# A change to a kernel

A Trainium2 kernel in Tile. Each change is traced through the code before it is run; then its result is given, and at the end why.

## The inputs

From the reference program:

~~~python
D_MODEL = 1024
BATCH = 1
SEQ = 512
DEPTH = 1
DEC_BATCH = 8
DEC_SEQ = 16
PAST_LEN = 1024
CHUNK = 64
Q_BLOCK = 128
RET_HEADS = 4
RET_KEY_DIM = 128
RET_VAL_DIM = 256
FOX_HEADS = 8
FOX_HEAD_DIM = 64
D_FF = 2816
PLE_DIM = 256
N_BRANCH = 2
ROPE_BASE = 10000.0
EPS = 1e-6
RET_QK_W = RET_HEADS * RET_KEY_DIM
RET_V_W = RET_HEADS * RET_VAL_DIM
FOX_W = FOX_HEADS * FOX_HEAD_DIM
IN_SIZES = (RET_QK_W, RET_QK_W, RET_V_W, RET_V_W, FOX_W, FOX_W, FOX_W, FOX_HEADS, N_BRANCH * D_MODEL)
IN_COLS = RET_QK_W * 2 + RET_V_W * 2 + FOX_W * 3 + FOX_HEADS + N_BRANCH * D_MODEL
kernel_name = "hybrid_retention_fox_streaming_step"
_drawn_inputs = setup_inputs
def setup_inputs(seed: int = 0) -> dict:
    key = jax.random.key(seed)
    ks = jax.random.split(key, 32)
    f32 = jnp.float32
    def nrm(k, shape, scale):
        return jax.random.normal(k, shape, f32) * scale
    def gain(k, shape):
        return 1.0 + 0.05 * jax.random.normal(k, shape, f32)
    return {
        'x_prompt': nrm(ks[0], (BATCH, SEQ, D_MODEL), 1.0),
        'x_sample': nrm(ks[1], (DEC_BATCH, DEC_SEQ, D_MODEL), 1.0),
        'p_prompt': nrm(ks[2], (DEPTH, BATCH, SEQ, PLE_DIM), 1.0),
        'p_sample': nrm(ks[3], (DEPTH, DEC_BATCH, DEC_SEQ, PLE_DIM), 1.0),
        'state_ret': nrm(ks[4], (DEPTH, DEC_BATCH, RET_HEADS, RET_KEY_DIM, RET_VAL_DIM), 0.1),
        'cache_fox_k': nrm(ks[5], (DEPTH, DEC_BATCH, PAST_LEN, FOX_HEADS, FOX_HEAD_DIM), 1.0),
        'cache_fox_v': nrm(ks[6], (DEPTH, DEC_BATCH, PAST_LEN, FOX_HEADS, FOX_HEAD_DIM), 1.0),
        'cache_fox_logf': jax.nn.log_sigmoid(2.0 + jax.random.normal(ks[7], (DEPTH, DEC_BATCH, PAST_LEN, FOX_HEADS), f32)),
        'norm_ffn1_g': gain(ks[8], (DEPTH, D_MODEL)),
        'ffn1_w_in': nrm(ks[9], (DEPTH, D_MODEL, 2 * D_FF), D_MODEL ** -0.5),
        'ffn1_w_out': nrm(ks[10], (DEPTH, D_FF, D_MODEL), D_FF ** -0.5),
        'norm_mix_g': gain(ks[11], (DEPTH, D_MODEL)),
        'w_in_mix': nrm(ks[12], (DEPTH, D_MODEL, IN_COLS), D_MODEL ** -0.5),
        'b_forget': 1.0 + 0.1 * jax.random.normal(ks[13], (DEPTH, FOX_HEADS), f32),
        'q_norm_g': gain(ks[14], (DEPTH, FOX_HEAD_DIM)),
        'k_norm_g': gain(ks[15], (DEPTH, FOX_HEAD_DIM)),
        'w_br_ret': nrm(ks[16], (DEPTH, RET_V_W, D_MODEL), RET_V_W ** -0.5),
        'w_br_fox': nrm(ks[17], (DEPTH, FOX_W, D_MODEL), FOX_W ** -0.5),
        'w_out': nrm(ks[18], (DEPTH, D_MODEL, D_MODEL), D_MODEL ** -0.5),
        'norm_ffn2_g': gain(ks[19], (DEPTH, D_MODEL)),
        'ffn2_w_in': nrm(ks[20], (DEPTH, D_MODEL, 2 * D_FF), D_MODEL ** -0.5),
        'ffn2_w_out': nrm(ks[21], (DEPTH, D_FF, D_MODEL), D_FF ** -0.5),
        'norm_ple_g': gain(ks[22], (DEPTH, D_MODEL)),
        'w_ple': nrm(ks[23], (DEPTH, PLE_DIM, D_MODEL), PLE_DIM ** -0.5),
        'w_ple_gate': nrm(ks[24], (DEPTH, D_MODEL, D_MODEL), D_MODEL ** -0.5),
    }
def setup_inputs(seed=0):
    import zlib
    import numpy as np
    out = dict(_drawn_inputs(seed))
    spreads = {}
    factors = {'cache_fox_logf': 3.866, 'q_norm_g': 6.945, 'norm_ffn2_g': 3.352, 'norm_ple_g': 148.66}
    for name, (base, spread) in spreads.items():
        noise = np.random.default_rng([zlib.crc32(name.encode()), seed]).standard_normal(out[name].shape)
        drawn = base * np.exp(spread * noise) if base else spread * noise
        out[name] = __import__('jax').numpy.asarray(drawn.astype(out[name].dtype))
    for name, factor in factors.items():
        out[name] = (out[name] * factor).astype(out[name].dtype)
    return out
~~~

## The kernel

This version passes the check below. Parts that the changes do not touch are left out, as marked.

~~~python
import heapq
from contextlib import ExitStack
import numpy as np
import concourse.bass as bass
import concourse.tile as tile
from concourse import mybir
from concourse._compat import with_exitstack
F32 = mybir.dt.float32
F32R = mybir.dt.float32r
I32 = mybir.dt.int32
AF = mybir.ActivationFunctionType
ALU = mybir.AluOpType
AX = mybir.AxisListType
PSUM = bass.MemoryType.PSUM
DRAM = bass.MemoryType.DRAM
P = 128
D = 1024
KC = D // P
S = 512
NB = 8
L = 16
T = S + NB * L
TB = T // P
H2 = T // 2
HALVES = (slice(0, H2), slice(H2, T))
PAST = 1024
RH, DK, DV = 4, 128, 256
FH, FD = 8, 64
DFF = 2816
NF = DFF // P
F_GROUPS = (4, 4, 3)
PLE = 256
EPS = 1e-6
NEG = -1.0e30
CHUNK = 64
ROPE_BASE = 10000.0
FSCALE = FD ** -0.5
O_RQ, O_RK, O_RV, O_RG = 0, 512, 1024, 2048
O_FQ, O_FK, O_FV, O_ZG = 3072, 3584, 4096, 4616
LEAD = 30.0
FILL_P0, FILL_P1, FILL_S, FILL_R, FILL_B = 1.6, 1.6, 10.0, 3.0, 8.0
SM = {}
# ... lines 43 to 49 left out
SM_COLS = _at
def _gammas():
    return 1.0 - 2.0 ** (-5.0 - np.arange(RH, dtype=np.float64))
def shape_constants():
# ... lines 54 to 60 left out
    def put(name, a):
        lo, hi = SM[name]
        sm[: a.shape[0], lo:hi] = a
# ... lines 64 to 75 left out
    scale = DK ** -0.5
# ... lines 77 to 97 left out
    pos = np.concatenate([np.arange(S), PAST + np.tile(np.arange(L), NB)]).astype(f32)
# ... lines 99 to 112 left out
def kernel_body(
    ctx: ExitStack, tc: tile.TileContext,
    x_prompt, x_sample, p_prompt, p_sample, state_ret, cache_k, cache_v, cache_logf,
    norm_ffn1_g, ffn1_w_in, ffn1_w_out, norm_mix_g, w_in_mix, b_forget, q_norm_g, k_norm_g,
    w_br_ret, w_br_fox, w_out, norm_ffn2_g, ffn2_w_in, ffn2_w_out, norm_ple_g, w_ple, w_ple_gate,
    c_small, c_rmask, c_smask, c_gq, c_rope, c_sel,
    y_prompt, y_sample, o_state_p, o_fk_p, o_fv_p, o_lf_p, o_state_s, o_fk_s, o_fv_s, o_lf_s,
):
    nc = tc.nc
    gam = [float(v) for v in _gammas()]
    const = ctx.enter_context(tc.tile_pool(name="const", bufs=1))
    wp = ctx.enter_context(tc.tile_pool(name="wp", bufs=1))
    bp = ctx.enter_context(tc.tile_pool(name="bp", bufs=1))
    tp = ctx.enter_context(tc.tile_pool(name="tp", bufs=1))
    pp = ctx.enter_context(tc.tile_pool(name="pp", bufs=1, space=PSUM))
    dp = ctx.enter_context(tc.tile_pool(name="dp", bufs=1, space=DRAM))
    NBLK, NKV, NATT, NTMP, NRAW, NW, NTINY = 28, 12, 8, 10, 3, 4, 24
    uid = [0]
    def nm(base):
        uid[0] += 1
        return f"{base}_{uid[0]}"
    slots = {"blk": NBLK, "kv": NKV, "att": NATT}
    def blk(shape=(P, T), dt=F32, tag="blk"):
        n = 1
        for s in shape[1:]:
            n *= s
        assert n <= T
        return bp.tile(list(shape), dt, tag=tag, name=nm(tag), bufs=slots[tag])
    def tmp(shape=(P, H2), dt=F32):
        return bp.tile(list(shape), dt, tag="tmp", name=nm("tmp"), bufs=NTMP)
    def tiny(n):
        return tp.tile([P, n], F32, tag=f"tiny{8 if n <= 8 else 40}", name=nm("ty"), bufs=NTINY if n <= 8 else 12)
    def bank(tag="pa"):
        return pp.tile([P, 512], F32, tag=tag, name=nm(tag), bufs=6 if tag == "pa" else 2)
    def pair(tag="pa"):
        return [bank(tag), bank(tag)]
    clock, issued = [0.0], []
    def tick(inst, us):
        clock[0] += us
        if not issued or clock[0] - issued[-1][0] > 1.0:
            issued.append((clock[0], inst.ins.name))
    def mm(out, lhsT, rhs, start, stop, **kw):
        n = 1
        for d in rhs.shape[1:]:
            n *= d
        i = nc.tensor.matmul(out, lhsT, rhs, start=start, stop=stop, **kw)
        tick(i, max(n, 256) / 2400.0 if rhs.dtype == F32R else n / 600.0)
    def load(out, in_, lead=LEAD, queue=None):
        i = (queue or nc.sync).dma_start(out, in_)
        at = clock[0] - lead
        name = next((nm_ for c, nm_ in reversed(issued) if c <= at), None)
        if name is not None:
            tc.add_manual_dep(i.ins, name, mybir.DependencyInfo(mybir.DependencyClass.NoSync, mybir.DependencyReason.SCHED_ONLY), reason="no tile taken too soon")
    sm = const.tile([P, SM_COLS], F32, name="sm")
    nc.scalar.dma_start(sm[:, :P], c_small[:, :P])
    cs = {k: sm[:, lo:hi] for k, (lo, hi) in SM.items()}
    ident = cs["ident"]
    ones = const.tile([P, P], F32, name="ones")
    nc.vector.memset(ones, 1.0)
    def transpose(out, in_):
        tick(nc.tensor.transpose(out, in_, ident[: in_.shape[0], : in_.shape[0]]), 0.11)
    gains = const.tile([P, 4, KC], F32, name="gains")
    gain_src = (norm_ffn1_g, norm_mix_g, norm_ffn2_g, norm_ple_g)
    def load_gain(n):
        nc.scalar.dma_start(gains[:, n, :], gain_src[n][0].rearrange("(c p) -> p c", p=P))
    load_gain(0)
    def raw_unit(src, kc, n):
        r = wp.tile([P, kc, n], F32, tag="raw", name=nm("raw"), bufs=NRAW)
        nc.sync.dma_start(r, src.rearrange("(c p) n -> p c n", p=P))
        return r
    def split_w(raw):
        kc, n = raw.shape[1], raw.shape[2]
        hi = wp.tile([P, kc, n], F32R, tag="wh", name=nm("wh"), bufs=NW)
        lo = wp.tile([P, kc, n], F32R, tag="wl", name=nm("wl"), bufs=NW)
        nc.scalar.copy(hi, raw)
        nc.vector.tensor_tensor(lo, raw, hi, op=ALU.subtract)
        return hi, lo
    def split_x(hi, lo, src):
        nc.scalar.copy(hi, src)
        nc.vector.tensor_tensor(lo, src, hi, op=ALU.subtract)
    def gemm_t(ps, w, xs, k0=0, first=True, last=True):
        wh, wl = w
        kc = wh.shape[1]
        for k in range(kc):
            xh, xl = xs[k0 + k]
            for n, (a, b) in enumerate(((wh, xh), (wh, xl), (wl, xh))):
                for hf in range(2):
                    mm(ps[hf][:, :H2], a[:, k, :], b[:, HALVES[hf]],
                       first and k == 0 and n == 0, last and k == kc - 1 and n == 2)
    def gemm_n(out, w, xs, t, k0=0, first=True, last=True):
        wh, wl = w
        kc = wh.shape[1]
        tok = slice(t * P, (t + 1) * P)
        for k in range(kc):
            xh, xl = xs[k0 + k]
            for n, (a, b) in enumerate(((xh, wh), (xh, wl), (xl, wh))):
                mm(out, a[:, tok], b[:, k, :], first and k == 0 and n == 0, last and k == kc - 1 and n == 2)
    def parts(ts):
        out = []
        for t in ts:
            hi, lo = blk(dt=F32R), blk(dt=F32R)
            split_x(hi, lo, t)
            out.append((hi, lo))
        return out
    def rsqrt_mean(src, n, inv):
        v, y, a = tiny(n), tiny(n), tiny(n)
        nc.vector.tensor_scalar(v, src, inv, EPS, op0=ALU.mult, op1=ALU.add)
        yi = y.bitcast(I32)
        nc.vector.tensor_scalar(yi, v.bitcast(I32), 1, None, op0=ALU.logical_shift_right)
        nc.vector.tensor_scalar(yi, yi, -1.0, float(0x5F3759DF), op0=ALU.mult, op1=ALU.add)
        for _ in range(3):
            nc.vector.tensor_tensor(a, y, y, op=ALU.mult)
            nc.vector.scalar_tensor_tensor(a, a, -0.5, v, op0=ALU.mult, op1=ALU.mult)
            nc.vector.scalar_tensor_tensor(y, a, 1.5, y, op0=ALU.add, op1=ALU.mult)
        return y
    def spread(rt):
        b0, b1 = bank(), bank()
        for t in range(TB):
            dst = b0[:, t * P:(t + 1) * P] if t < 4 else b1[:, :P]
            mm(dst, rt[:, t:t + 1].to_broadcast([P, P]), ident, True, True)
        return b0, b1
    def norm(x, n, want_rows=True):
        xs = []
        acc = blk()
        for c in range(KC):
            g = gains[:, n, c:c + 1]
            hi, lo = blk(dt=F32R), blk(dt=F32R)
            nc.scalar.activation(hi, x[c], AF.Copy, scale=g)
            nc.vector.scalar_tensor_tensor(lo, x[c], g, hi, op0=ALU.mult, op1=ALU.subtract)
            xs.append((hi, lo))
            if c == 0:
                nc.scalar.activation(acc, x[c], AF.Square)
            else:
                sq = blk()
                nc.scalar.activation(sq, x[c], AF.Square)
                nc.vector.tensor_tensor(acc, acc, sq, op=ALU.add)
        ps = bank()
        for t in range(TB):
            mm(ps[:, t:t + 1], acc[:, t * P:(t + 1) * P], ones[:, 0:1], True, True)
        rt = rsqrt_mean(ps[:, :TB], TB, 1.0 / D)
        rtok = const.tile([P, TB], F32, name=nm("rtok"))
        nc.vector.tensor_copy(rtok, rt)
        rb = None
        if want_rows:
            b0, b1 = spread(rtok)
            rb = blk()
            nc.scalar.copy(rb[:, :S], b0)
            nc.scalar.copy(rb[:, S:], b1[:, :P])
        return xs, rtok, rb
    def ffn(x, n, w_in, w_o, ahead=()):
        xs, _, rb = norm(x, n)
        pair0 = 0
        for npair in F_GROUPS:
            acts = []
            for pr in range(pair0, pair0 + npair):
                raws = ahead if pr == 0 and ahead else [raw_unit(w_in[:, off + pr * 256: off + (pr + 1) * 256], KC, 256) for off in (0, DFF)]
                for f in range(2):
                    psg, psu = pair(), pair()
                    gemm_t(psg, split_w(raws[0][:, :, f * P:(f + 1) * P]), xs)
                    gemm_t(psu, split_w(raws[1][:, :, f * P:(f + 1) * P]), xs)
                    na = len(acts)
                    ah, al = (blk(dt=F32R, tag="kv" if na < 6 else "att" if na < 10 else "blk") for _ in range(2))
                    for hf, sl in enumerate(HALVES):
                        g, a = tmp(), tmp()
                        nc.vector.tensor_tensor(g, psg[hf][:, :H2], rb[:, sl], op=ALU.mult)
                        nc.scalar.activation(g, g, AF.Silu)
                        nc.vector.tensor_tensor(a, g, psu[hf][:, :H2], op=ALU.mult)
                        split_x(ah[:, sl], al[:, sl], a)
                    acts.append((ah, al))
            for op in range(KC // 2):
                raws = []
                for u in range(2):
                    r0 = (2 * pair0 + u * npair) * P
                    raws.append(raw_unit(w_o[r0:r0 + npair * P, op * 256:(op + 1) * 256], npair, 256))
                for o in range(2):
                    ps = pair()
                    for u in range(2):
                        gemm_t(ps, split_w(raws[u][:, :, o * P:(o + 1) * P]), acts, u * npair, u == 0, u == 1)
                    xc = x[2 * op + o]
                    for hf, sl in enumerate(HALVES):
                        t = tmp()
                        nc.vector.scalar_tensor_tensor(t, ps[hf][:, :H2], 0.5, rb[:, sl], op0=ALU.mult, op1=ALU.mult)
                        nc.vector.tensor_tensor(xc[:, sl], xc[:, sl], t, op=ALU.add)
            pair0 += npair
    def token_rows(pr, sa):
        p2 = pr.rearrange("b s d -> (b s) d")
        s2 = sa.rearrange("b s d -> (b s) d")
        return [p2[t * P:(t + 1) * P, :] if t < 4 else s2 for t in range(TB)]
    xsrc = token_rows(x_prompt, x_sample)
    x, xins, ahead = [], [], []
    with tc.manual_schedule(engines={mybir.EngineType.SP}):
        for q in range(KC // 2):
            cols = slice(q * 256, (q + 1) * 256)
            xin = []
            for t in range(0, TB, 2):
                xi = blk([P, 2, 256])
                if t < 4:
                    nc.sync.dma_start(xi, x_prompt[0, t * P:(t + 2) * P, cols].rearrange("(t p) d -> p t d", p=P))
                else:
                    nc.sync.dma_start(xi[:, 0, :], xsrc[4][:, cols])
                xin += [xi[:, 0, :], xi[:, 1, :]]
            xins.append(xin)
            if q < 2:
                ahead.append(raw_unit(ffn1_w_in[0][:, q * DFF:q * DFF + 256], KC, 256))
    for q in range(KC // 2):
        for c in range(2):
            xc = blk()
            b0, b1 = bank(), bank()
            for t in range(TB):
                dst = b0[:, t * P:(t + 1) * P] if t < 4 else b1[:, :P]
                transpose(dst, xins[q][t][:, c * P:(c + 1) * P])
            nc.vector.tensor_copy(xc[:, :S], b0)
            nc.scalar.copy(xc[:, S:], b1[:, :P])
            x.append(xc)
    ffn(x, 0, ffn1_w_in[0], ffn1_w_out[0], ahead)
    nc.scalar.dma_start(sm[:, P:], c_small[:, P:])
    for n in (1, 2, 3):
        load_gain(n)
    xs, rtok, rb = norm(x, 1)
    spill = dp.tile([KC, P, T], F32, name="spill")
    for c in range(KC):
        nc.sync.dma_start(spill[c], x[c])
    wm = w_in_mix[0]
    deferred = []
    def defer(us, thunk):
        uid[0] += 1
        heapq.heappush(deferred, (clock[0] + us, uid[0], thunk))
    def pump(everything=False):
        while deferred and (everything or deferred[0][0] <= clock[0]):
            heapq.heappop(deferred)[2]()
    zdram = dp.tile([32, P, T], F32, name="zdram")
    vdram = dp.tile([RH, P, TB, DV], F32, name="vdram")
    ple = dp.tile([4, P, TB, 256], F32, name="ple")
    retd = dp.tile([2 * RH, P, T], F32, name="retd")
    Z_RQ, Z_RK, Z_RG, Z_G1, Z_G0 = 0, 4, 8, 16, 24
    class Unit:
        def __init__(self, kind, col, n, take, done=None):
            self.kind, self.col, self.n, self.take, self.done = kind, col, n, take, done
            self.w = [None, None]
        def load(self):
            self.raw = raw_unit(wm[:, self.col:self.col + self.n], KC, self.n)
        def split(self, i):
            self.w[i] = split_w(self.raw[:, :, i * P:(i + 1) * P] if self.kind == "t" else self.raw[:, i * 4:(i + 1) * 4, :])
    def run_units(units):
        units[0].load()
        units[0].split(0)
        if units[0].kind == "n":
            units[0].split(1)
        if len(units) > 1:
            units[1].load()
        for n, u in enumerate(units):
            if n + 2 < len(units):
                units[n + 2].load()
            nxt = units[n + 1] if n + 1 < len(units) else None
            if u.kind == "t":
                for o in range(2):
                    wh, wl = u.w[o]
                    for hf, sl in enumerate(HALVES):
                        ps = bank("pg")
                        for k in range(KC):
                            xh, xl = xs[k]
                            for m, (a, b) in enumerate(((wh, xh), (wh, xl), (wl, xh))):
                                mm(ps[:, :H2], a[:, k, :], b[:, sl], k == 0 and m == 0, k == KC - 1 and m == 2)
                            if k % 2 == 1:
                                yield
                            if hf == 0 and k == 3:
                                if o == 0:
                                    u.split(1)
                                elif nxt:
                                    nxt.split(0)
                            if hf == 1 and k == 3 and o == 1 and nxt and nxt.kind == "n":
                                nxt.split(1)
                        u.take(ps, o, hf)
            else:
                for t in range(TB):
                    ps = bank("pg")
                    for h in range(2):
                        gemm_n(ps[:, :u.n], u.w[h], xs, t, 4 * h, h == 0, h == 1)
                        if t == 1 and h == 0 and nxt:
                            nxt.split(0)
                        if t == 3 and h == 0 and nxt and nxt.kind == "n":
                            nxt.split(1)
                        yield
                    u.take(ps, t)
            if u.done:
                u.done()
            u.w = u.raw = None
    def spill_t(n0):
        z = [None]
        def take(ps, o, hf):
            if hf == 0:
                z[0] = bp.tile([P, T], F32, tag="zt", name=nm("zt"), bufs=2)
            sl = HALVES[hf]
            nc.vector.tensor_tensor(z[0][:, sl], ps[:, :H2], rb[:, sl], op=ALU.mult)
            if hf == 1:
                nc.sync.dma_start(zdram[n0 + o], z[0])
        return take
    def spill_v(hd):
        def take(ps, t):
            z = tmp([P, DV])
            nc.scalar.activation(z, ps[:, :DV], AF.Copy, scale=rtok[:, t:t + 1])
            nc.sync.dma_start(vdram[hd, :, t, :], z)
        return take
    gq_row = const.tile([P, FD], F32, name="gq_row")
    nc.sync.dma_start(gq_row, q_norm_g.to_broadcast([P, FD]))
    gk_row = const.tile([P, FD], F32, name="gk_row")
    nc.sync.dma_start(gk_row, k_norm_g.to_broadcast([P, FD]))
    bf_row = const.tile([P, FH], F32, name="bf_row")
    nc.sync.dma_start(bf_row, b_forget.to_broadcast([P, FH]))
    NZ = TB * FH
    v_p = [[None] * 4 for _ in range(2)]
# ... lines 424 to 426 left out
    ofv_s = o_fv_s.rearrange("z b s h d -> (z b s) (h d)")
    ofk_s = o_fk_s.rearrange("z b s h d -> (z b s) (h d)")
    zt = const.tile([P, TB, FH], F32, name="zt")
    lf = const.tile([P, NZ], F32, name="lf")
    c8 = const.tile([P, NZ], F32, name="c8")
    c8n = const.tile([P, NZ], F32, name="c8n")
    cn = const.tile([P, FH], F32, name="cn")
    def v_take(hu):
        def take(ps, t):
            r = rtok[:, t:t + 1]
            hsl = slice(hu * 256, (hu + 1) * 256)
            if t < 4:
                if t % 2 == 0:
                    vt = blk([P, 2, 256], tag="kv")
                    v_p[hu][t], v_p[hu][t + 1] = vt[:, 0, :], vt[:, 1, :]
                dst = v_p[hu][t]
            else:
                dst = vnew[:, hsl]
            nc.scalar.activation(dst, ps[:, :256], AF.Copy, scale=r)
            nc.sync.dma_start(ofv_p[t * P:(t + 1) * P, hsl] if t < 4 else ofv_s[:, hsl], dst)
            if hu == 1:
                nc.vector.scalar_tensor_tensor(zt[:, t, :], ps[:, 256:256 + FH], r, bf_row, op0=ALU.mult, op1=ALU.add)
        return take
    def forget_gates():
        z2 = zt.rearrange("p t h -> p (t h)")
        ax, e, u, l1, w = (tiny(NZ) for _ in range(5))
        nc.vector.scalar_tensor_tensor(ax, z2, -1.0, z2, op0=ALU.mult, op1=ALU.max)
        nc.scalar.activation(e, ax, AF.Exp, scale=-1.0)
        nc.vector.tensor_scalar(u, e, 1.0, None, op0=ALU.add)
        nc.scalar.activation(l1, u, AF.Ln)
        nc.vector.tensor_scalar(w, u, -1.0, None, op0=ALU.add)
        nc.vector.tensor_tensor(w, e, w, op=ALU.subtract)
        nc.vector.reciprocal(u, u)
        nc.vector.tensor_tensor(w, w, u, op=ALU.mult)
        nc.vector.tensor_tensor(l1, l1, w, op=ALU.add)
        nc.vector.tensor_scalar(ax, z2, 0.0, None, op0=ALU.min)
        nc.vector.tensor_tensor(lf, ax, l1, op=ALU.subtract)
        nc.sync.dma_start(o_lf_p[0, 0].rearrange("(t p) h -> p t h", p=P), lf[:, :4 * FH].rearrange("p (t h) -> p t h", h=FH))
        nc.sync.dma_start(o_lf_s[0].rearrange("b l h -> (b l) h"), lf[:, 4 * FH:])
        defer(4.0, forget_sums)
    def forget_sums():
        psc = bank()
        for t in range(4):
            for t2 in range(t + 1):
                mm(psc[:, t * FH:(t + 1) * FH], cs["triu"] if t2 == t else ones, lf[:, t2 * FH:(t2 + 1) * FH], t2 == 0, t2 == t)
        mm(psc[:, 4 * FH:NZ], cs["trib"], lf[:, 4 * FH:], True, True)
        nc.vector.tensor_scalar(c8, psc[:, :NZ], 1.0 / FSCALE, None, op0=ALU.mult)
        nc.vector.tensor_scalar(c8n, psc[:, :NZ], -1.0 / FSCALE, None, op0=ALU.mult)
        nc.vector.tensor_copy(cn, psc[:, 4 * FH:NZ])
        defer(3.0, sample_sums)
# ... lines 477 to 481 left out
    qk_out = {}
    def att(dt=F32, shape=(P, 512)):
        return blk(shape, dt, tag="att")
    class QK:
        def __init__(self, hu, is_q):
            self.hu, self.is_q = hu, is_q
            self.fs = []
        def take(self, ps, t):
            if t == 0:
                self.ms = tiny(4 * TB)
            f, sq = tmp([P, 256]), tmp([P, 256])
            nc.scalar.activation(f, ps[:, :256], AF.Copy, scale=rtok[:, t:t + 1])
            nc.scalar.activation(sq, f, AF.Square)
            nc.vector.tensor_reduce(self.ms[:, 4 * t:4 * t + 4], sq.rearrange("p (h d) -> p h d", d=FD), axis=AX.X, op=ALU.add)
            self.fs.append(f)
        def done(self):
            self.rs = rsqrt_mean(self.ms, 4 * TB, 1.0 / FD)
            self.stages = []
            for t in (4, 0, 1, 2, 3):
                defer(1.0 + 0.7 * ((t + 1) % TB), lambda t=t: self.scale(t))
        def scale(self, t):
            hu, is_q, f = self.hu, self.is_q, self.fs[t]
            f3 = f.rearrange("p (h d) -> p h d", d=FD)
# ... lines 505 to 507 left out
            hsl = slice(hu * 256, (hu + 1) * 256)
            if not is_q:
                nc.sync.dma_start(ofk_p[t * P:(t + 1) * P, hsl] if t < 4 else ofk_s[:, hsl], f)
            if t < 4:
                st = att(shape=(P, 4, P))
                nc.vector.memset(st[:, :, FD:], 0.0)
                nc.scalar.copy(st[:, :, :FD], f3)
                cc = (c8 if is_q else c8n)[:, t * FH + hu * 4:t * FH + hu * 4 + 4]
                one_at, c_at = (FD + 1, FD) if is_q else (FD, FD + 1)
                nc.vector.tensor_copy(st[:, :, c_at:c_at + 1], cc.unsqueeze(2))
                nc.vector.memset(st[:, :, one_at:one_at + 1], 1.0)
                self.stages.append(st)
                if t == 3:
                    qk_out[hu, is_q] = [blk([P, 512], tag="kv") for _ in range(4)]
                    for h in range(4):
                        defer(2.0 + 0.5 * h, lambda h=h: self.flip(h))
            else:
                defer(2.0, self.flip_sample)
        def flip(self, h):
            out = qk_out[self.hu, self.is_q][h]
            pt = bank()
            for t in range(4):
                transpose(pt[:, t * P:(t + 1) * P], self.stages[t][:, h, :])
            if h % 2 == 0:
                nc.vector.tensor_copy(out, pt)
            else:
                nc.scalar.copy(out, pt)
        def flip_sample(self):
            pt = bank()
            for pr in range(2):
                transpose(pt[:, pr * P:(pr + 1) * P], self.fs[4][:, pr * P:(pr + 1) * P])
            if self.is_q:
                for h2 in range(2):
                    rows = slice(h2 * FD, (h2 + 1) * FD)
                    nc.vector.tensor_copy(qbd[self.hu][rows, :, :, h2, :],
                                          pt[rows, :256].rearrange("p (r b l) -> p r b l", r=2, b=NB))
            else:
                nc.vector.tensor_copy(knew[:, self.hu * 2:self.hu * 2 + 2, :], pt[:, :256].rearrange("p (r t) -> p r t", r=2))
    suft, sel = [], []
    def cache_sums():
        clf = att(shape=(P, NB, 8, FH))
        load(clf.rearrange("p b j h -> p b (j h)"), cache_logf[0].rearrange("b (p j) h -> p b (j h)", j=8))
        suf = att(shape=(P, 8, NB, FH))
        nc.vector.memset(suf[:, 7], 0.0)
        for j in range(6, -1, -1):
            nc.vector.tensor_tensor(suf[:, j], suf[:, j + 1], clf[:, :, j + 1, :], op=ALU.add)
        tot = tmp([P, NB, FH])
        nc.vector.tensor_tensor(tot, suf[:, 0], clf[:, :, 0, :], op=ALU.add)
        for s in range(2):
            sr, sf = att(shape=(P, 4, P)), blk([P, 4, P], F32R)
            load(sr.rearrange("p b m -> p (b m)"), c_sel[:, s * 512:(s + 1) * 512])
            nc.vector.tensor_copy(sf, sr)
            sel.append(sf)
        def second():
            pso = bank()
            mm(pso[:, :64], cs["tris"], tot.rearrange("p b h -> p (b h)"), True, True)
            s3 = suf.rearrange("p j b h -> p j (b h)")
            nc.vector.tensor_tensor(s3, s3, pso[:, :64].unsqueeze(1).to_broadcast([P, 8, 64]), op=ALU.add)
            defer(3.0, third)
        def third():
            for s in range(2):
                pt = bank()
                for j in range(4):
                    transpose(pt[:64, j * P:(j + 1) * P], suf[:, 4 * s + j].rearrange("p b h -> p (b h)"))
                both = blk([P, 512], F32R)
                nc.scalar.activation(both[:64, :], pt[:64, :], AF.Copy, scale=1.0 / FSCALE)
                nc.vector.scalar_tensor_tensor(both[64:, :], pt[:64, :], 1.0 / FSCALE, both[:64, :], op0=ALU.mult, op1=ALU.subtract)
                suft.append(both)
        defer(6.0, second)
    cnq = const.tile([P, NB], F32, name="cnq")
    cnt = const.tile([FH, P], F32, name="cnt")
    snew = const.tile([P, NB, L], F32, name="snew")
    mnew = const.tile([P, NB], F32, name="mnew")
    def sample_sums():
        cnl = tmp([P, FH, L])
        nc.vector.tensor_tensor(cnl, cn.unsqueeze(2).to_broadcast([P, FH, L]),
                                cs["lmask"].unsqueeze(1).to_broadcast([P, FH, L]), op=ALU.mult)
        def second():
            pcn = bank()
            mm(pcn[:, :NB], cnl.rearrange("p h l -> p (h l)"), cs["bsel"], True, True)
            transpose(pcn[:FH, P:2 * P], c8n[:, 4 * FH:NZ])
            nc.vector.tensor_copy(cnq, pcn[:, :NB])
            nc.vector.tensor_copy(cnt, pcn[:FH, P:2 * P])
        defer(2.0, second)
    def qof(pr, b):
        return qbd[pr // 2][:, pr % 2, b, :, :].rearrange("p h l -> p (h l)")
    def sample_new():
        ps = bank()
        mm(ps[:, :P], cs["sel8"][:FH, :], cnt, True, False, skip_group_check=True)
        for b in range(NB):
            for pr in range(4):
                mm(ps[pr * 32:(pr + 1) * 32, b * L:(b + 1) * L], qof(pr, b), knew[:, pr, b * L:(b + 1) * L],
                   False, b == NB - 1, skip_group_check=True)
        nc.vector.tensor_tensor(snew, ps[:, :P].rearrange("p (b l) -> p b l", b=NB),
                                cs["cmask"].unsqueeze(1).to_broadcast([P, NB, L]), op=ALU.add)
        nc.vector.tensor_reduce(mnew, snew, axis=AX.X, op=ALU.max)
# ... lines 604 to 607 left out
        ps = bank()
# ... lines 609 to 615 left out
        def normed():
            nc.vector.reciprocal(rc, sm_)
            nc.vector.tensor_scalar(pe[:, :n], pe[:, :n], rc, None, op0=ALU.mult)
            defer(1.5, flipped)
        def flipped():
            pt = bank()
            for j in range(i + 1):
                transpose(pt[:, j * P:(j + 1) * P], pe[:, j * P:(j + 1) * P])
            pts = att()
            nc.scalar.copy(pts[:, :n], pt[:, :n])
            defer(1.5, lambda: values(pts))
        def values(pts):
            pr, h2 = h // 2, h % 2
            if h2 == 0 and i == 0:
                pair_bank[0] = bank()
            po = pair_bank[0]
            for j in range(i + 1):
                mm(po[h2 * FD:(h2 + 1) * FD, i * P:n], v_p[hu][j][:, h * FD:(h + 1) * FD],
                   pts[:, j * P:(j + 1) * P], j == 0, j == i, skip_group_check=True)
            if h2 == 1 and i == 3:
                fox[hu * 2 + pr] = blk()
                nc.vector.tensor_copy(fox[hu * 2 + pr][:, :S], po)
        defer(2.0, normed)
    fox_s = const.tile([P, 4, P], F32, name="fox_s")
    class Sample:
        def __init__(self, b):
            self.b = b
        def loads(self):
            self.k, self.v = [], []
            src = [c[0, self.b].rearrange("(p j) h d -> p j (h d)", j=8) for c in (cache_k, cache_v)]
            for to, rows, js in ((self.k, src[0], (0, 4)), (self.k, src[0], (4, 8)), (self.v, src[1], (0, 4)), (self.v, src[1], (4, 8))):
                for j in range(*js):
                    t = blk([P, 512], tag="kv")
                    load(t, rows[:, j, :], 60.0, nc.gpsimd)
                    to.append(t)
# ... lines 651 to 665 left out
            def scores():
                mm(self.ps[s][pr * 32:(pr + 1) * 32, :], qof(pr, self.b), kts, False, True, skip_group_check=True)
                if pr == 3:
                    nc.vector.tensor_reduce(self.mx[:, s:s + 1], self.ps[s], axis=AX.X, op=ALU.max)
                    if s == 1:
                        self.softmax()
# ... lines 672 to 701 left out
        def values(self, s, pts, n):
            for j in range(n):
                for pr in range(4):
                    rhs = (self.v[4 * s + j] if s < 2 else vnew)[:, pr * P:(pr + 1) * P]
                    mm(self.po[pr * 32:(pr + 1) * 32, :P], pts[:, j * P + pr * 32:j * P + (pr + 1) * 32], rhs,
                       s == 0 and j == 0, s == 2, skip_group_check=True)
            if s == 2:
                om = tmp([P, P])
                nc.vector.scalar_tensor_tensor(om, self.po[:, :P], self.rc, cs["bd"], op0=ALU.mult, op1=ALU.mult)
                defer(1.5, lambda: self.fold(om))
        def fold(self, om):
            pf = bank()
            mm(pf[:, :64], om, cs["fold"], True, True)
            b = self.b
            nc.vector.tensor_copy(fox_s[:, :, b * L:(b + 1) * L], pf[:, :64].rearrange("p (r l) -> p r l", r=4))
    class Retention:
        def __init__(self, hd):
            self.hd = hd
        def loads(self):
            hd, half = self.hd, DK // 2
            self.z = []
            for n in (Z_RK + hd, Z_RQ + hd):
                r, w = blk(tag="kv"), blk(tag="kv")
                load(r, zdram[n], 40.0, nc.gpsimd)
                load(w[:half, :], zdram[n, half:, :], 40.0, nc.gpsimd)
                load(w[half:, :], zdram[n, :half, :], 40.0, nc.gpsimd)
                self.z.append((r, w))
            self.mask = blk([P, S], tag="att")
            load(self.mask, c_rmask[hd], 40.0, nc.gpsimd)
# ... lines 731 to 743 left out
        def rotate(self, n):
            r, w = self.z[n]
            nc.vector.tensor_tensor(r, r, tab[0], op=ALU.mult)
            nc.vector.tensor_tensor(w, w, tab[1], op=ALU.mult)
            nc.vector.tensor_tensor(r, r, w, op=ALU.add)
# ... lines 749 to 779 left out
        def sizes(self):
            pm = bank()
            for t in range(TB):
                for dvb in range(2):
                    mm(pm[:, t:t + 1], self.o[dvb][1][:, t * P:(t + 1) * P], ones[:, 0:1], dvb == 0, dvb == 1)
            self.ro = rsqrt_mean(pm[:, :TB], TB, 1.0 / DV)
        def flip(self):
            hd, kr = self.hd, self.z[0][0]
            pk, pk2 = bank(), bank()
            for t in range(TB):
                transpose(pk[:, t * P:(t + 1) * P] if t < 4 else pk2[:, :P], kr[:, t * P:(t + 1) * P])
            self.kd = att(shape=(P, 4, P))
            for t in range(4):
                nc.vector.tensor_scalar(self.kd[:, t, :], pk[:, t * P:(t + 1) * P], cs["kd"][:, hd * 4 + t:hd * 4 + t + 1], None, op0=ALU.mult)
            self.kbs = [att(shape=(P, 4, P)) for _ in range(2)]
            for bb in range(NB):
                nc.vector.tensor_scalar(self.kbs[bb // 4][:, bb % 4, :], pk2[:, :P], cs["ksd"][:, hd * NB + bb:hd * NB + bb + 1], None, op0=ALU.mult)
        def gate(self, dvb):
            g = blk()
            load(g, zdram[Z_RG + 2 * self.hd + dvb])
            nc.scalar.activation(g, g, AF.Silu)
            o = self.o[dvb][0]
            nc.vector.tensor_tensor(o, o, g, op=ALU.mult)
        def finish(self):
            s0, s1 = spread(self.ro)
            for dvb in range(2):
                o = self.o[dvb][0]
                nc.vector.tensor_tensor(o[:, :S], o[:, :S], s0, op=ALU.mult)
                nc.vector.tensor_tensor(o[:, S:], o[:, S:], s1[:, :P], op=ALU.mult)
                nc.sync.dma_start(retd[2 * self.hd + dvb], o)
# ... lines 810 to 826 left out
    def unit_v(hu):
        return Unit("n", O_FV + hu * 256, 256 + (FH if hu else 0), v_take(hu), forget_gates if hu else (lambda: ready.add("v0")))
    def unit_qk(hu, q):
        u = qk[hu, q]
        return Unit("n", (O_FQ if q else O_FK) + hu * 256, 256, u.take, lambda: (u.done(), ready.add((hu, q))))
    def units_t(n0, col, count):
        return [Unit("t", col + n * P, 256, spill_t(n0 + n)) for n in range(0, count, 2)]
    units = [unit_v(1), unit_qk(0, True), unit_qk(0, False), unit_v(0), unit_qk(1, True), unit_qk(1, False)]
    units += units_t(Z_RQ, O_RQ, RH) + units_t(Z_RK, O_RK, RH)
    units += [Unit("n", O_RV + hd * DV, DV, spill_v(hd)) for hd in range(RH)]
    units[-1].done = lambda: ready.add("rv")
    units += units_t(Z_RG, O_RG, 8)
    units[-1].done = lambda: ready.add("rg")
    units += units_t(Z_G1, O_ZG + D, 8) + units_t(Z_G0, O_ZG, 8)
    feed = run_units(units)
    def fill(us):
        end = clock[0] + us
        while clock[0] < end:
            if next(feed, feed) is feed:
                clock[0] = end
            pump()
    def until(what):
        while what not in ready:
            next(feed)
            pump()
    def drain():
        for _ in feed:
            pump()
# ... lines 855 to 857 left out
    for hu in (0, 1):
        if hu == 1:
            until((1, False))
            fill(8.0)
        for h in range(4):
# ... lines 863 to 876 left out
    fill(FILL_B)
    pump(True)
    for pr in range(4):
        nc.vector.tensor_copy(fox[pr][:, S:], fox_s[:, pr, :])
    tab = []
    for n in range(2):
        r = blk()
        load(r, c_rope[n])
        tab.append(r)
    gqt, smt = blk([P, RH, P]), blk([P, RH, P])
    load(gqt, c_gq)
# ... lines 888 to 903 left out
    drain()
    pump(True)
    def fetch(n):
        z = blk()
        load(z, zdram[n])
        return z
    def embed():
        pT = [blk(), blk()]
        for t, src in enumerate(token_rows(p_prompt[0], p_sample[0])):
            pi = tmp([P, PLE])
            load(pi, src)
            pt = bank()
            for c in range(2):
                transpose(pt[:, c * P:(c + 1) * P], pi[:, c * P:(c + 1) * P])
            for c in range(2):
                nc.vector.tensor_copy(pT[c][:, t * P:(t + 1) * P], pt[:, c * P:(c + 1) * P])
        p_x = parts(pT)
        for q in range(4):
            pw = split_w(raw_unit(w_ple[0][:, q * 256:(q + 1) * 256], 2, 256))
            for t in range(TB):
                ps = bank("pg")
                gemm_n(ps[:, :256], pw, p_x, t)
                r = tmp([P, 256])
                nc.scalar.copy(r, ps[:, :256])
                nc.sync.dma_start(ple[q, :, t, :], r)
    fox_x = parts(fox)
    embed()
    ys = []
    for br, w, zn, kc in ((1, w_br_fox[0], Z_G1, 4), (0, w_br_ret[0], Z_G0, KC)):
        if br:
            bx = fox_x
        else:
            ret = []
            for n in range(KC):
                o = blk()
                load(o, retd[n])
                ret.append(o)
            bx = parts(ret)
        for op in range(KC // 2):
            raw = raw_unit(w[:, op * 256:(op + 1) * 256], kc, 256)
            for o in range(2):
                g = fetch(zn + 2 * op + o)
                nc.scalar.activation(g, g, AF.Sigmoid)
                ps = pair("pa")
                gemm_t(ps, split_w(raw[:, :, o * P:(o + 1) * P]), bx)
                for hf, sl in enumerate(HALVES):
                    nc.vector.tensor_tensor(g[:, sl], g[:, sl], ps[hf][:, :H2], op=ALU.mult)
                if br:
                    ys.append(g)
                else:
                    y = ys[2 * op + o]
                    nc.vector.tensor_tensor(y, y, g, op=ALU.add)
    x = []
    for c in range(KC):
        xc = blk()
        load(xc, spill[c])
        x.append(xc)
    y_x = parts(ys)
    for op in range(KC // 2):
        raw = raw_unit(w_out[0][:, op * 256:(op + 1) * 256], KC, 256)
        for o in range(2):
            ps = pair("pa")
            gemm_t(ps, split_w(raw[:, :, o * P:(o + 1) * P]), y_x)
            xc = x[2 * op + o]
            for hf, sl in enumerate(HALVES):
                nc.vector.tensor_tensor(xc[:, sl], xc[:, sl], ps[hf][:, :H2], op=ALU.add)
    ffn(x, 2, ffn2_w_in[0], ffn2_w_out[0])
    xs, rtok, _ = norm(x, 3, False)
    yrows = token_rows(y_prompt, y_sample)
    for q in range(4):
        cols = slice(q * 256, (q + 1) * 256)
        graw = raw_unit(w_ple_gate[0][:, cols], KC, 256)
        gw = [split_w(graw[:, u * 4:(u + 1) * 4, :]) for u in range(2)]
        for t in range(TB):
            pl, g = tmp([P, 256]), tmp([P, 256])
            load(pl, ple[q, :, t, :])
            ps = bank()
            for u in range(2):
                gemm_n(ps[:, :256], gw[u], xs, t, 4 * u, u == 0, u == 1)
            nc.scalar.activation(g, ps[:, :256], AF.Sigmoid, scale=rtok[:, t:t + 1])
            nc.vector.tensor_tensor(g, g, pl, op=ALU.mult)
            px = bank()
            for c in range(2):
                transpose(px[:, c * P:(c + 1) * P], x[2 * q + c][:, t * P:(t + 1) * P])
            nc.vector.tensor_tensor(g, g, px[:, :256], op=ALU.add)
            nc.sync.dma_start(yrows[t][:, cols], g)
_INS = [
    "x_prompt", "x_sample", "p_prompt", "p_sample", "state_ret", "cache_fox_k", "cache_fox_v", "cache_fox_logf",
    "norm_ffn1_g", "ffn1_w_in", "ffn1_w_out", "norm_mix_g", "w_in_mix", "b_forget", "q_norm_g", "k_norm_g",
    "w_br_ret", "w_br_fox", "w_out", "norm_ffn2_g", "ffn2_w_in", "ffn2_w_out", "norm_ple_g", "w_ple", "w_ple_gate",
]
_OUTS = [
    (1, S, D), (NB, L, D), (1, 1, RH, DK, DV), (1, 1, S, FH, FD), (1, 1, S, FH, FD), (1, 1, S, FH),
    (1, NB, RH, DK, DV), (1, NB, L, FH, FD), (1, NB, L, FH, FD), (1, NB, L, FH),
]
def kernel(**inputs):
    import concourse.bacc as _bacc
    from concourse.bass_utils import run_bass_kernel_spmd as _run
    nc = _bacc.Bacc("TRN2", target_bir_lowering=False, num_devices=1)
    arrays, args = {}, []
    given = {name: np.ascontiguousarray(inputs[name]) for name in _INS}
    given.update(shape_constants())
    for name, a in given.items():
        arrays[f"in_{name}_dram"] = a
        args.append(nc.dram_tensor(f"in_{name}_dram", a.shape, mybir.dt.from_np(a.dtype), kind="ExternalInput").ap())
    for i, shape in enumerate(_OUTS):
        args.append(nc.dram_tensor(f"out_{i}_dram", shape, F32, kind="ExternalOutput").ap())
    with tile.TileContext(nc, schedule_with_timeline_sim=True) as tc:
        kernel_body(tc, *args)
    r = _run(nc, [arrays], core_ids=[0])
    return tuple(r.results[0][f"out_{i}_dram"] for i in range(len(_OUTS)))
~~~

## The check

Each version is built for the chip and then run in the instruction-level simulator with its race detector on. The run must end, and the outputs must be finite and agree with the reference within bounds. A version can fail by a data race, a semaphore race, a deadlock, NaN or inf, wrong values, a read of memory that it has not written, or a refusal by the build. The simulator fills memory that was never written with NaN and refuses most reads of bytes that still belong to an earlier tile. Tile gives a tile its slot at its first write; tiles of one tag take their slots in the order in which the code first writes them, while other ready work may be reordered; a deadlock over slots is found when the kernel is built.

## Change 1, to the kernel above

~~~diff
--- before.py
+++ after.py
@@ -207,10 +207,10 @@
             xh, xl = xs[k0 + k]
             for n, (a, b) in enumerate(((xh, wh), (xh, wl), (xl, wh))):
                 mm(out, a[:, tok], b[:, k, :], first and k == 0 and n == 0, last and k == kc - 1 and n == 2)
-    def parts(ts):
+    def parts(ts, tags=("blk", "blk")):
         out = []
         for t in ts:
-            hi, lo = blk(dt=F32R), blk(dt=F32R)
+            hi, lo = (blk(dt=F32R, tag=tag) for tag in tags)
             split_x(hi, lo, t)
             out.append((hi, lo))
         return out
@@ -231,45 +231,53 @@
             dst = b0[:, t * P:(t + 1) * P] if t < 4 else b1[:, :P]
             mm(dst, rt[:, t:t + 1].to_broadcast([P, P]), ident, True, True)
         return b0, b1
-    def norm(x, n, want_rows=True):
-        xs = []
-        acc = blk()
-        for c in range(KC):
-            g = gains[:, n, c:c + 1]
+    class Norm:
+        def __init__(self, n):
+            self.n, self.xs, self.squares = n, [], []
+        def add(self, xc):
+            c = len(self.xs)
+            g = gains[:, self.n, c:c + 1]
             hi, lo = blk(dt=F32R), blk(dt=F32R)
-            nc.scalar.activation(hi, x[c], AF.Copy, scale=g)
-            nc.vector.scalar_tensor_tensor(lo, x[c], g, hi, op0=ALU.mult, op1=ALU.subtract)
-            xs.append((hi, lo))
-            if c == 0:
-                nc.scalar.activation(acc, x[c], AF.Square)
+            nc.scalar.activation(hi, xc, AF.Copy, scale=g)
+            nc.vector.scalar_tensor_tensor(lo, xc, g, hi, op0=ALU.mult, op1=ALU.subtract)
+            self.xs.append((hi, lo))
+        def square(self, xc):
+            if not self.squares:
+                self.acc = blk()
+                nc.scalar.activation(self.acc, xc, AF.Square)
             else:
                 sq = blk()
-                nc.scalar.activation(sq, x[c], AF.Square)
-                nc.vector.tensor_tensor(acc, acc, sq, op=ALU.add)
-        ps = bank()
-        for t in range(TB):
-            mm(ps[:, t:t + 1], acc[:, t * P:(t + 1) * P], ones[:, 0:1], True, True)
-        rt = rsqrt_mean(ps[:, :TB], TB, 1.0 / D)
-        rtok = const.tile([P, TB], F32, name=nm("rtok"))
-        nc.vector.tensor_copy(rtok, rt)
-        rb = None
-        if want_rows:
-            b0, b1 = spread(rtok)
-            rb = blk()
-            nc.scalar.copy(rb[:, :S], b0)
-            nc.scalar.copy(rb[:, S:], b1[:, :P])
-        return xs, rtok, rb
-    def ffn(x, n, w_in, w_o, ahead=()):
-        xs, _, rb = norm(x, n)
+                nc.scalar.activation(sq, xc, AF.Square)
+                nc.vector.tensor_tensor(self.acc, self.acc, sq, op=ALU.add)
+            self.squares.append(xc)
+        def token_stats(self):
+            ps = bank()
+            for t in range(TB):
+                mm(ps[:, t:t + 1], self.acc[:, t * P:(t + 1) * P], ones[:, 0:1], True, True)
+            rt = rsqrt_mean(ps[:, :TB], TB, 1.0 / D)
+            self.rtok = const.tile([P, TB], F32, name=nm("rtok"))
+            nc.vector.tensor_copy(self.rtok, rt)
+        def row_stats(self):
+            b0, b1 = spread(self.rtok)
+            self.rb = blk()
+            nc.scalar.copy(self.rb[:, :S], b0)
+            nc.scalar.copy(self.rb[:, S:], b1[:, :P])
+    def ffn(x, norm, w_in, w_o, done, ahead=()):
+        xs = norm.xs
         pair0 = 0
         for npair in F_GROUPS:
             acts = []
             for pr in range(pair0, pair0 + npair):
                 raws = ahead if pr == 0 and ahead else [raw_unit(w_in[:, off + pr * 256: off + (pr + 1) * 256], KC, 256) for off in (0, DFF)]
                 for f in range(2):
-                    psg, psu = pair(), pair()
+                    psg, psu = pair(), pair("pg" if f else "pa")
                     gemm_t(psg, split_w(raws[0][:, :, f * P:(f + 1) * P]), xs)
+                    if pr == 0 and f == 0:
+                        norm.token_stats()
                     gemm_t(psu, split_w(raws[1][:, :, f * P:(f + 1) * P]), xs)
+                    if pr == 0 and f == 0:
+                        norm.row_stats()
+                    rb = norm.rb
                     na = len(acts)
                     ah, al = (blk(dt=F32R, tag="kv" if na < 6 else "att" if na < 10 else "blk") for _ in range(2))
                     for hf, sl in enumerate(HALVES):
@@ -293,6 +301,8 @@
                         t = tmp()
                         nc.vector.scalar_tensor_tensor(t, ps[hf][:, :H2], 0.5, rb[:, sl], op0=ALU.mult, op1=ALU.mult)
                         nc.vector.tensor_tensor(xc[:, sl], xc[:, sl], t, op=ALU.add)
+                    if pair0 + npair == sum(F_GROUPS):
+                        done(xc)
             pair0 += npair
     def token_rows(pr, sa):
         p2 = pr.rearrange("b s d -> (b s) d")
@@ -305,7 +315,7 @@
             cols = slice(q * 256, (q + 1) * 256)
             xin = []
             for t in range(0, TB, 2):
-                xi = blk([P, 2, 256])
+                xi = blk([P, 2, 256], tag="kv")
                 if t < 4:
                     nc.sync.dma_start(xi, x_prompt[0, t * P:(t + 2) * P, cols].rearrange("(t p) d -> p t d", p=P))
                 else:
@@ -314,6 +324,7 @@
             xins.append(xin)
             if q < 2:
                 ahead.append(raw_unit(ffn1_w_in[0][:, q * DFF:q * DFF + 256], KC, 256))
+    norm1 = Norm(0)
     for q in range(KC // 2):
         for c in range(2):
             xc = blk()
@@ -324,14 +335,20 @@
             nc.vector.tensor_copy(xc[:, :S], b0)
             nc.scalar.copy(xc[:, S:], b1[:, :P])
             x.append(xc)
-    ffn(x, 0, ffn1_w_in[0], ffn1_w_out[0], ahead)
+            norm1.add(xc)
+    for xc in x:
+        norm1.square(xc)
+    mix_norm = Norm(1)
+    spill = dp.tile([KC, P, T], F32, name="spill")
+    def to_mixer(xc):
+        mix_norm.add(xc)
+        mix_norm.square(xc)
+        nc.sync.dma_start(spill[len(mix_norm.xs) - 1], xc)
+    ffn(x, norm1, ffn1_w_in[0], ffn1_w_out[0], to_mixer, ahead)
     nc.scalar.dma_start(sm[:, P:], c_small[:, P:])
     for n in (1, 2, 3):
         load_gain(n)
-    xs, rtok, rb = norm(x, 1)
-    spill = dp.tile([KC, P, T], F32, name="spill")
-    for c in range(KC):
-        nc.sync.dma_start(spill[c], x[c])
+    xs = mix_norm.xs
     wm = w_in_mix[0]
     deferred = []
     def defer(us, thunk):
@@ -388,6 +405,10 @@
                     ps = bank("pg")
                     for h in range(2):
                         gemm_n(ps[:, :u.n], u.w[h], xs, t, 4 * h, h == 0, h == 1)
+                        if n == 0 and t == 0 and h == 1:
+                            mix_norm.token_stats()
+                        if n == 0 and t == 3 and h == 1:
+                            mix_norm.row_stats()
                         if t == 1 and h == 0 and nxt:
                             nxt.split(0)
                         if t == 3 and h == 0 and nxt and nxt.kind == "n":
@@ -403,14 +424,14 @@
             if hf == 0:
                 z[0] = bp.tile([P, T], F32, tag="zt", name=nm("zt"), bufs=2)
             sl = HALVES[hf]
-            nc.vector.tensor_tensor(z[0][:, sl], ps[:, :H2], rb[:, sl], op=ALU.mult)
+            nc.vector.tensor_tensor(z[0][:, sl], ps[:, :H2], mix_norm.rb[:, sl], op=ALU.mult)
             if hf == 1:
                 nc.sync.dma_start(zdram[n0 + o], z[0])
         return take
     def spill_v(hd):
         def take(ps, t):
             z = tmp([P, DV])
-            nc.scalar.activation(z, ps[:, :DV], AF.Copy, scale=rtok[:, t:t + 1])
+            nc.scalar.activation(z, ps[:, :DV], AF.Copy, scale=mix_norm.rtok[:, t:t + 1])
             nc.sync.dma_start(vdram[hd, :, t, :], z)
         return take
     gq_row = const.tile([P, FD], F32, name="gq_row")
@@ -433,7 +454,7 @@
     cn = const.tile([P, FH], F32, name="cn")
     def v_take(hu):
         def take(ps, t):
-            r = rtok[:, t:t + 1]
+            r = mix_norm.rtok[:, t:t + 1]
             hsl = slice(hu * 256, (hu + 1) * 256)
             if t < 4:
                 if t % 2 == 0:
@@ -490,7 +511,7 @@
             if t == 0:
                 self.ms = tiny(4 * TB)
             f, sq = tmp([P, 256]), tmp([P, 256])
-            nc.scalar.activation(f, ps[:, :256], AF.Copy, scale=rtok[:, t:t + 1])
+            nc.scalar.activation(f, ps[:, :256], AF.Copy, scale=mix_norm.rtok[:, t:t + 1])
             nc.scalar.activation(sq, f, AF.Square)
             nc.vector.tensor_reduce(self.ms[:, 4 * t:4 * t + 4], sq.rearrange("p (h d) -> p h d", d=FD), axis=AX.X, op=ALU.add)
             self.fs.append(f)
@@ -928,7 +949,7 @@
                 nc.sync.dma_start(ple[q, :, t, :], r)
     fox_x = parts(fox)
     embed()
-    ys = []
+    ys, y_x = [], []
     for br, w, zn, kc in ((1, w_br_fox[0], Z_G1, 4), (0, w_br_ret[0], Z_G0, KC)):
         if br:
             bx = fox_x
@@ -953,12 +974,14 @@
                 else:
                     y = ys[2 * op + o]
                     nc.vector.tensor_tensor(y, y, g, op=ALU.add)
+                    tag = "kv" if len(y_x) < 6 else "att"
+                    y_x += parts([y], (tag, tag))
     x = []
     for c in range(KC):
         xc = blk()
         load(xc, spill[c])
         x.append(xc)
-    y_x = parts(ys)
+    norm2 = Norm(2)
     for op in range(KC // 2):
         raw = raw_unit(w_out[0][:, op * 256:(op + 1) * 256], KC, 256)
         for o in range(2):
@@ -967,8 +990,14 @@
             xc = x[2 * op + o]
             for hf, sl in enumerate(HALVES):
                 nc.vector.tensor_tensor(xc[:, sl], xc[:, sl], ps[hf][:, :H2], op=ALU.add)
-    ffn(x, 2, ffn2_w_in[0], ffn2_w_out[0])
-    xs, rtok, _ = norm(x, 3, False)
+            norm2.add(xc)
+            norm2.square(xc)
+    norm3 = Norm(3)
+    def to_ple(xc):
+        norm3.add(xc)
+        norm3.square(xc)
+    ffn(x, norm2, ffn2_w_in[0], ffn2_w_out[0], to_ple)
+    xs = norm3.xs
     yrows = token_rows(y_prompt, y_sample)
     for q in range(4):
         cols = slice(q * 256, (q + 1) * 256)
@@ -980,7 +1009,9 @@
             ps = bank()
             for u in range(2):
                 gemm_n(ps[:, :256], gw[u], xs, t, 4 * u, u == 0, u == 1)
-            nc.scalar.activation(g, ps[:, :256], AF.Sigmoid, scale=rtok[:, t:t + 1])
+            if q == 0 and t == 0:
+                norm3.token_stats()
+            nc.scalar.activation(g, ps[:, :256], AF.Sigmoid, scale=norm3.rtok[:, t:t + 1])
             nc.vector.tensor_tensor(g, g, pl, op=ALU.mult)
             px = bank()
             for c in range(2):
~~~

### Trace

1. Hunks in order.
   - `parts` takes `tags`.
   - `norm` becomes class `Norm`: `add`, `square`, `token_stats`, `row_stats`. It touches `gains[:, self.n, c:c+1]`, tag `blk`, banks of tag `pa`, and const `rtok`.
   - `ffn` takes `norm` and `done`. `psu` comes from `pg` when f=1, the statistics move between gemms, and `done(xc)` is called in the last group.
   - `xi` moves to tag `kv`.
   - `norm1.add` is called per chunk, with the squares after.
   - `mix_norm`, `spill` and `to_mixer` are made before the first `ffn`.
   - `run_units` issues the mixer statistics at n=0, t=0 and t=3.
   - `spill_t`, `spill_v`, `v_take` and `QK.take` read `mix_norm.rb` and `mix_norm.rtok`.
   - `y_x` is built inside the branch loop with tags `kv` and `att`.
   - `norm2` and `norm3` are filled incrementally, and `norm3.token_stats` is issued at q=0, t=0.

2. Tag `kv` at the start. Four values of q times three tiles is 12 `xi` tiles against `NKV` = 12. Acts with na<6 then ask for 12 `kv` tiles in the first group. The `xi` tiles are last read by the transposes that build `x`, which wait on no act. Eight acts per group use 12 `kv` and 4 `att` tiles. The tag holds.

3. Tag `blk` at the start. `x` takes 8 and `norm1.xs` takes 16, making 24. `acc` is the 25th, leaving 3 slots for the seven `sq` tiles. Each `sq` is released by its add into `acc`. `rb` then makes 26, or 25 once `acc` is released by the size matmuls. This fits 28.

4. Can the PSUM banks lock in the first `ffn` pass? First writes of tag `pa` run psg0, psg1, the statistics `ps`, psu0, psu1, b0, b1. That is seven against six slots. psg and psu cannot be released until `rb` exists, and `rb` needs b1. The statistics bank is read by the first `tensor_scalar` of `rsqrt_mean`, which depends only on its own five matmuls. Slots come from a free pool, so b1 takes that bank and no cycle forms. With f=1, psg uses `pa` and psu uses the two `pg` banks. Both `pg` banks are released by the reads of psu, which `rb` does not hold back any more.

5. Is `norm.rb` defined when read? `rb = norm.rb` runs for pr=0, f=0 after `norm.row_stats()`, so the attribute exists. `token_stats` sets `self.rtok` before `row_stats` calls `spread(self.rtok)`. `self.acc` was completed by the eight `norm1.square` calls. The names resolve.

6. Last group of the first `ffn`: pair0=8, npair=3, sum 11. `done(xc)` is called for op=0, o=0 with x[0], then onward to x[7]. It needs 16 `blk` tiles for hi and lo, one `acc`, and `sq` tiles. `norm1.xs` was last read by the gate and up gemms of that group, which all precede the output gemms. The live count is 8 (x) + 1 (rb) + 16 + 1 (acc) = 26, leaving 2 for `sq`. No slot cycle is seen.

7. What do these `add` calls read? `mix_norm = Norm(1)`, and `to_mixer` calls `mix_norm.add(xc)`. The lines are:
   `g = gains[:, self.n, c:c + 1]`
   `nc.scalar.activation(hi, xc, AF.Copy, scale=g)`
   With n=1, the first call reads `gains[:, 1, 0:1]`, a middle one (c=4) reads `gains[:, 1, 4:5]`, and the last reads `gains[:, 1, 7:8]`.

8. Who writes `gains[:, 1, :]`? `load_gain(0)` near the top fills only `gains[:, 0, :]`, which is 8 columns of the 32. The other rows are filled by
   `for n in (1, 2, 3):`
   `    load_gain(n)`
   and that loop stands after `ffn(x, norm1, ffn1_w_in[0], ffn1_w_out[0], to_mixer, ahead)`. Before the change `norm(x, 1)` came after the loop. Now all eight reads of row 1 are traced inside the `ffn` call, ahead of the loads.

9. Could scheduling rescue this? Dependencies are tracked in the order the code traces. The DMA into `gains[:, 1, :]` comes later and overlaps earlier reads, so it is a write after a read and is made to wait for them. Each read therefore precedes the write on every schedule. `gains` is a `const` tile with its own name and no earlier tenant, and nothing else printed writes it. The bytes were never written and hold the NaN fill. ScalarE computes func(scale * in + bias), as the Trainium skill's ScalarE page "ScalarE: Activation LUTs" states, so NaN in scale spoils all of `hi`. The VectorE `lo` reads the same column.

10. Row 1 values would pass through `mix_norm.xs` into every mixer gemm if the run went on. The statistics stay finite, since `square` uses no gain. This is no race, since the later DMA is ordered behind the reads.

11. Mixer statistics. `units[0]` is `unit_v(1)`, kind "n". At t=0, h=1 `token_stats` runs before `u.take(ps, 0)` reads `mix_norm.rtok`. `row_stats` runs at t=3, far ahead of the first `spill_t`. These close. Omitted lines may read the old `rtok` or `rb` names; that cannot be judged here.

12. Later places. `y_x` takes 6×2 = 12 `kv` and 2×2 = 4 `att` tiles, and retention's users are finished after `drain()` and `pump(True)`. `Norm(2)` and `Norm(3)` read rows 2 and 3, loaded long before. In the w_out loop `x` 8, xs 16 and `acc` 1 leave 3 `blk` slots. `norm3.token_stats` precedes the sigmoid that reads `norm3.rtok`.

13. Weighing. No slot or bank cycle was found that would stop the build. The certain fault is the read of `gains[:, 1, c]` in `to_mixer` before any write, on every schedule and in the first `ffn`. It could be reported as NaN on the way, but its nature is a read of never-written memory. The forecast is that failure.

Verdict before the run: it reads memory that it has not written, or goes out of bounds (chance of passing: 3 in 100).

### Result

The version read memory that it had not written, or went out of bounds.

~~~text
RuntimeError: Attempt to read data for sbuf tensor gains_76 (id: 8) accessed memory that's uninitialized
~~~

## Trying a fix

Steps 7 to 9 found it. The message's `gains_76` is the const tile `gains`; the bytes are row 1, read by `mix_norm.add` inside the first `ffn`. A repair must trace `load_gain(1)` before that call. Moving the whole loop also keeps rows 2 and 3 early.

~~~diff
--- before.py
+++ after.py
@@ -345,8 +345,8 @@
         mix_norm.square(xc)
         nc.sync.dma_start(spill[len(mix_norm.xs) - 1], xc)
+    for n in (1, 2, 3):
+        load_gain(n)
     ffn(x, norm1, ffn1_w_in[0], ffn1_w_out[0], to_mixer, ahead)
     nc.scalar.dma_start(sm[:, P:], c_small[:, P:])
-    for n in (1, 2, 3):
-        load_gain(n)
     xs = mix_norm.xs
     wm = w_in_mix[0]
~~~

All three rows are now written before any `add` reads them in traced order, so each read waits for its load. The loop takes no slot and no added space, and rows are disjoint from row 0. The rest of `sm` is first needed after the `ffn`. The remaining risk is a fault hidden until now: a slot cycle over the 28 `blk` slots or the banks, or an omitted line that reads old `rb` or `rtok`. Neither shows in the printed code. Chance of passing: 88 in 100.

The patched version passed the check.

The run confirms that tracing the three gain loads before the first `ffn` cures the fault, and no second fault showed; the patched version was not run on a chip. The patch orders nothing beyond each read behind its own load, and gives up no part of the change. Rows 2 and 3 were already loaded before their readers, so moving them was not needed. No other printed place needs mending.

## Why change 1 failed

The deciding rule is that Tile takes dependencies in traced order: a load traced after a read waits for that read instead of feeding it. The rule comes from the code's order and is borne out by the message and the passing run. The original kernel called `norm(x, 1)` after the loop of loads, and that order protected it. By the failing order a chip would scale the mixer input by leftover SBUF bytes, a real harm (not run).

The trace in hindsight. The forecast was right. Step 8 decided it, by asking who writes `gains[:, 1, :]` before `to_mixer` reads it; step 9 ruled out a rescue by scheduling, and step 10 rightly said that this is no race.

Two counts are off. Step 2 says "Eight acts per group"; `F_GROUPS = (4, 4, 3)` gives eight in the first two groups, but six in the last, which uses 12 `kv` tiles and no `att` tile. Step 8 says "all eight reads of row 1"; there are eight columns, each read by the activation for `hi` and by the `scalar_tensor_tensor` for `lo`, so sixteen reads.

Step 11 left open whether omitted lines use the old `rtok` or `rb`, and step 12 says retention's users are finished although part of that code is left out. The patched version keeps the same tags, banks and statistics order. Its pass shows that no such name, slot cycle or bank cycle stops the check; it does not prove each live count of steps 2 to 6.

To carry over. When a computation is moved earlier through a callback, list every operand it reads, constants such as gain rows included, and confirm that a load covering that slice is traced before the first instruction that reads it.
